# A change to a kernel

A Trainium2 kernel in Tile for eight cores. Each change is traced through the code before it is run; then its result is given, and at the end why.

## The inputs

From the reference program:

~~~python
D_MODEL = 1024
BATCH = 1
SEQ = 1024
DEPTH = 1
CHUNK = 64
D_MIX = D_MODEL
D_HGRN = D_MIX // 2
D_CONV = D_MIX - D_HGRN
HGRN_HEAD_DIM = 128
HGRN_HEADS = D_HGRN // HGRN_HEAD_DIM
CONV_WIDTH = 3
CONV_GROUPS = 8
EPS = 1e-6
IN_COLS = 4 * D_HGRN + 4 * D_CONV
kernel_name = "hgrn2_shortconv_parallel_hybrid"
_drawn_inputs = setup_float32
def setup_float32(seed: int = 0) -> dict:
    key = jax.random.key(0)
    ks = jax.random.split(key, 9)
    f32 = jnp.float32
    x = jax.random.normal(ks[0], (BATCH, SEQ, D_MODEL), f32)
    norm_gain = 1.0 + 0.02 * jax.random.normal(ks[1], (DEPTH, D_MODEL), f32)
    w_in = jax.random.normal(ks[2], (DEPTH, D_MODEL, IN_COLS), f32) * D_MODEL ** -0.5
    lb_logits = 1.0 + 0.1 * jax.random.normal(ks[3], (DEPTH + 1, D_HGRN), f32)
    conv_w = jax.random.normal(ks[4], (DEPTH, CONV_WIDTH, D_CONV), f32) * CONV_WIDTH ** -0.5
    hgrn_norm_gain = 1.0 + 0.02 * jax.random.normal(ks[5], (DEPTH, D_HGRN), f32)
    conv_norm_gain = 1.0 + 0.02 * jax.random.normal(ks[6], (DEPTH, D_CONV), f32)
    w_out = jax.random.normal(ks[7], (DEPTH, D_MIX, D_MODEL), f32) * D_MIX ** -0.5
    final_norm_gain = 1.0 + 0.02 * jax.random.normal(ks[8], (D_MODEL,), f32)
    return {"x": x, "norm_gain": norm_gain, "w_in": w_in, "lb_logits": lb_logits,
            "conv_w": conv_w, "hgrn_norm_gain": hgrn_norm_gain,
            "conv_norm_gain": conv_norm_gain, "w_out": w_out,
            "final_norm_gain": final_norm_gain}
def setup_float32(seed=0):
    import zlib
    import numpy as np
    out = dict(_drawn_inputs(seed))
    spreads = {}
    factors = {}
    for name, (base, spread) in spreads.items():
        noise = np.random.default_rng([zlib.crc32(name.encode()), seed]).standard_normal(out[name].shape)
        drawn = base * np.exp(spread * noise) if base else spread * noise
        out[name] = __import__('jax').numpy.asarray(drawn.astype(out[name].dtype))
    for name, factor in factors.items():
        out[name] = (out[name] * factor).astype(out[name].dtype)
    return out
def setup_inputs():
    return {k: jnp.asarray(v).astype(jnp.bfloat16) for k, v in setup_float32(0).items()}
~~~

## The kernel

This version passes the check below.

~~~python
import ml_dtypes
import numpy as np
import concourse.bass as bass
import concourse.tile as tile
from concourse import mybir
from concourse.kernels.custom_comms.operand import DstId, remote_transfer
from concourse.libnrt import (
    TRN2_NUM_CORES_PER_NODE,
    PhysicalAddress,
    get_dma_mask_from_physical,
    logical_to_physical_core_id,
)
NODE = TRN2_NUM_CORES_PER_NODE
FP = mybir.dt.float32
BF = mybir.dt.bfloat16
ACT = mybir.ActivationFunctionType
ALU = mybir.AluOpType
P = 128
T = 512
EPS = 1e-6
def input_shard_spec():
    heads = ("core_b", "hbm")
    return {
        "x": (None, "core_a", None),
        "lb_logits": (None, heads),
        "conv_w": (None, None, heads),
        "hgrn_norm_gain": (None, heads),
        "conv_norm_gain": (None, heads),
    }
def _peer(node, lg, rank):
    src = logical_to_physical_core_id(lg, node, trn_type="TRN2")
    dst = logical_to_physical_core_id(lg - lg % 8 + rank, node, trn_type="TRN2")
    pa = PhysicalAddress.from_phys(dst)
    return DstId(rid=pa.rid, pnc=pa.pnc), get_dma_mask_from_physical(src, dst)
def _pick(mask, taken, n):
    free = [e for e in range(16) if (mask & ~taken) >> e & 1][:n]
    assert len(free) == n
    return sum(1 << e for e in free)
def kernel(tc: tile.TileContext, ins: dict, outs: list) -> None:
    nc = tc.nc
    x = ins["x"][0]
    w_in = ins["w_in"][0]
    w_out = ins["w_out"][0]
    out = outs[0][0]
    eye = np.eye(P, dtype=np.float32)
    s = np.arange(P)
    tri = (s[:, None] <= s[None, :]).astype(np.float32)
    blk = (s[:, None] // 64 == s[None, :] // 64).astype(np.float32) / 64.0
    ctab = nc.inline_tensor(np.concatenate([eye, tri, blk], axis=1).astype(ml_dtypes.bfloat16), name="ctab")
    with (
        tc.sbuf_pool(name="sb", bufs=1) as sb,
        tc.psum_pool(name="ps", bufs=8) as ps,
    ):
        def bank(shape, dt=FP, name="bank"):
            return ps.tile(shape, dt, name=name, tag="bank")
        xt = []
        for m in range(4):
            xm = sb.tile([P, 1024], BF, name=f"x{m}")
            nc.sync.dma_start(out=xm[:], in_=x[m * P : (m + 1) * P, :])
            xt.append(xm)
        rows = sb.tile([16, P], BF, name="rows")
        cst = sb.tile([P, 384], BF, name="cst")
        warm = sb.tile([P, T], BF, name="warm")
        nc.vector.memset(rows[:], 0.0)
        nc.vector.memset(warm[:], 0.0)
        nc.scalar.dma_start(out=rows[0:8, :], in_=ins["norm_gain"][0].rearrange("(r c) -> r c", c=P))
        nc.scalar.dma_start(out=cst[:], in_=ctab[:, :])
        nc.scalar.dma_start(out=rows[10:12, :], in_=ins["lb_logits"][:, :])
        nc.gpsimd.dma_start(out=rows[8:9, :], in_=ins["hgrn_norm_gain"][:, :])
        nc.gpsimd.dma_start(out=rows[9:10, :], in_=ins["conv_norm_gain"][:, :])
        nc.gpsimd.dma_start(out=rows[12:15, :], in_=ins["conv_w"][0])
        ident = cst[:, 0:128]
        tri_m = cst[:, 128:256]
        blkones = cst[:, 256:384]
        pid = nc.sync.partition_id()
        h_s = pid % 4
        col = dict(q=0, f=1, i=2, za=3, u=4, b=5, c=6, zb=7)
        order = ["f", "za", "i", "u", "q", "c", "b", "zb"]
        w_v = w_in.rearrange("(k p) c -> p k c", p=P)
        W = {}
        for g in order:
            wg = sb.tile([P, 8, P], BF, name=f"w_{g}")
            nc.sync.dma_start(out=wg[:], in_=w_v[:, :, bass.ds(h_s * P + col[g] * 512, P)])
            W[g] = wg
        wo = sb.tile([P, 8, 1024], BF, name="wo")
        for q4 in range(2):
            nc.sync.dma_start(
                out=wo[:, 4 * q4 : 4 * q4 + 4, :],
                in_=w_out[512 * q4 : 512 * (q4 + 1), :].rearrange("(k p) d -> p k d", p=P),
            )
        xr = sb.tile([P, 1024], BF, name="xr")
        nc.sync.dma_start(out=xr[:], in_=x[bass.ds(h_s * P, P), :])
        fg = sb.tile([P, 1024], BF, name="fg")
        nc.sync.dma_start(out=fg[:], in_=ins["final_norm_gain"][None, :].to_broadcast([P, 1024]))
        hh = sb.tile([P, 8, 2], BF, name="hh")
        s_in = sb.tile([P, P], BF, name="s_in")
        mix_in = [sb.tile([P, 4, P], BF, name=f"mix_in{i}") for i in range(2)]
        rb = sb.tile([P, 8, 1024], BF, name="rb")
        coll = tc.collective(
            replica_groups=[list(range(8))],
            shared_outs=[hh[:], s_in[:], mix_in[0][:], mix_in[1][:], rb[:]],
            sems=11,
        )
        cc = coll.__enter__()
        sem_x, sem_s = cc.sems[:2]
        sem_m = cc.sems[2:4]
        sem_o = [None] + list(cc.sems[4:])
        def arms():
            for arm in tc.SwitchCoreId([mybir.EngineType.Pool], n=4 * NODE):
                yield arm.node_id_4 & 1, arm.logical, arm.logical % 8
        zero = sb.tile([P, P], BF, name="zero")
        nc.gpsimd.memset(zero[:], 0.0)
        ones = sb.tile([P, P], BF, name="ones")
        nc.vector.memset(ones[:], 1.0 / P)
        nhalf = sb.tile([P, 1], FP, name="nhalf")
        nc.gpsimd.memset(nhalf[:], -0.5)
        epst = sb.tile([P, 1], FP, name="epst")
        nc.vector.memset(epst[:], EPS)
        reset = sb.tile([P, 2, P], BF, name="reset")
        nc.vector.memset(reset[:], 1.0)
        nc.vector.memset(reset[:, :, 0:1], 0.0)
        sc = sb.tile([P, 4, P], BF, name="sc")
        nc.vector.memset(sc[:], 0.0)
        par = sb.tile([P, 16], FP, name="par")
        lbd = sb.tile([P, 4], FP, name="lbd")
        nfb = sb.tile([P, 1], FP, name="nfb")
        gain_a, gain_b = par[:, 8:9], par[:, 9:10]
        fa, fb = lbd[:, 2:3], lbd[:, 3:4]
        cw = par[:, 12:15]
        hT = sb.tile([P, 8, T], BF, name="hT")
        ss = sb.tile([P, 8], FP, name="ss")
        rs = sb.tile([P, 4], FP, name="rs")
        diag = [sb.tile([P, P], BF, name=f"diag{m}") for m in range(4)]
        junk = [sb.tile([P, 1024], BF, name=f"junk{m}") for m in range(4)]
        hx = sb.tile([P, 8, 2], BF, name="hx")
        E = mybir.EngineType
        ms = tc.manual_schedule(engines={E.Activation, E.PE, E.DVE})
        ms.__enter__()
        nc.scalar.preload_act_table_set("silu_and_others")
        wb = bank([P, T])
        for _ in range(9):
            nc.tensor.matmul(wb[:], warm[:, 0:P], warm[:], start=True, stop=True)
        def stat(m):
            nc.scalar.activation(junk[m][:, 0:512], xt[m][:, 0:512], ACT.Square, accum_out=ss[:, m : m + 1])
            nc.vector.scalar_tensor_tensor(
                junk[m][:, 512:], xt[m][:, 512:], 1.0, xt[m][:, 512:], ALU.mult, ALU.mult, accum_out=ss[:, m + 4 : m + 5])
            c = ss[:, m : m + 1]
            nc.vector.tensor_scalar(c, c, ss[:, m + 4 : m + 5], 1024 * EPS, ALU.add, ALU.add)
            nc.gpsimd.tensor_tensor(rs[:, m : m + 1], c, nhalf[:], ALU.pow)
        def mkdiag(m):
            nc.vector.tensor_scalar(diag[m][:], ident, rs[:, m : m + 1], 32.0, ALU.mult, ALU.mult)
        stat(0)
        stat(1)
        mkdiag(0)
        stat(2)
        mkdiag(1)
        stat(3)
        mkdiag(2)
        pp = bank([P, 16], BF)
        def trans(pair):
            tp = [bank([P, 2, 256]) for _ in range(4)]
            for mm in range(2):
                m = pair * 2 + mm
                for k in range(8):
                    nc.tensor.matmul(
                        tp[k // 2][:, k % 2, mm * P : (mm + 1) * P], xt[m][:, k * P : (k + 1) * P], diag[m][:],
                        start=True, stop=True)
            return tp
        def evac_dve(pair, tp, j):
            sl = slice(pair * 256, (pair + 1) * 256)
            nc.vector.tensor_tensor(
                hT[:, 2 * j : 2 * j + 2, sl], tp[j][:], par[:, 2 * j : 2 * j + 2].unsqueeze(2).to_broadcast([P, 2, 256]), ALU.mult)
        def evac_act(pair, tp, j):
            sl = slice(pair * 256, (pair + 1) * 256)
            for i in range(2):
                k = 2 * j + i
                nc.scalar.activation(hT[:, k, sl], tp[j][:, i, :], ACT.Copy, scale=par[:, k : k + 1])
        th = sb.tile([P, T], FP, name="th")
        lf = sb.tile([P, T], FP, name="lf")
        kk = sb.tile([P, T], FP, name="kk")
        b = sb.tile([P, 4, P], FP, name="b")
        be = sb.tile([P, 4, P], FP, name="be")
        enb = sb.tile([P, T], FP, name="enb")
        eb = sb.tile([P, 4, P], FP, name="eb")
        kinv = sb.tile([P, T], BF, name="kinv")
        flat = lambda ap: ap.rearrange("p a c -> p (a c)")
        tp0 = trans(0)
        nc.tensor.transpose(pp[:], rows[:], cst[0:16, 0:16])
        nc.vector.tensor_copy(par[:], pp[:])
        evac_dve(0, tp0, 0)
        evac_act(0, tp0, 2)
        mkdiag(3)
        evac_dve(0, tp0, 1)
        evac_act(0, tp0, 3)
        tp1 = trans(1)
        evac_dve(1, tp1, 0)
        evac_act(1, tp1, 2)
        evac_dve(1, tp1, 1)
        evac_act(1, tp1, 3)
        nc.vector.tensor_sub(lbd[:, 0:1], par[:, 10:11], par[:, 11:12])
        nc.scalar.activation(lbd[:, 1:2], lbd[:, 0:1], ACT.Tanh, scale=0.5)
        nc.vector.tensor_scalar(lbd[:, 2:3], lbd[:, 1:2], 0.25, 0.75, ALU.mult, ALU.add)
        nc.vector.tensor_scalar(lbd[:, 3:4], lbd[:, 1:2], -0.25, 0.25, ALU.mult, ALU.add)
        nc.vector.tensor_scalar(nfb[:], fb, -1.0, None, ALU.mult)
        nc.vector.tensor_copy(hx[:], hT[:, :, 510:512])
        for node, lg, r in arms():
            dst, mask = _peer(node, lg, r ^ 4)
            cc.remote_dma_fused([remote_transfer(
                dst_ids=[dst], dma_engine_mask=_pick(mask, 0, 4), remote_sem=sem_x.sem,
                src=flat(hx[:]) if r < 4 else zero[:, 0:16], dst=flat(hh[:]))])
        cc.wait_inc(sem_x, 4, acquire=[hh[:]])
        f_ps = [bank([P, 256]) for _ in range(2)]
        korder = [0, 1, 4, 5, 2, 3, 6, 7]
        for hf in range(2):
            sl = slice(hf * 256, (hf + 1) * 256)
            for k in korder:
                nc.tensor.matmul(f_ps[hf][:], W["f"][:, k, :], hT[:, k, sl], start=(k == 0), stop=(k == 7))
            nc.scalar.activation(th[:, sl], f_ps[hf][:], ACT.Tanh, scale=0.5)
        def proj_k(acc, g, ks, rhs):
            for k in ks:
                nc.tensor.matmul(acc, W[g][:, k, :], rhs(k), start=(k == 0), stop=(k == 7))
        def full(k):
            return hT[:, k, :]
        za_p = bank([P, T])
        proj_k(za_p[:], "za", range(8), full)
        sz_a = sb.tile([P, T], BF, name="sz_a")
        nc.scalar.activation(sz_a[:], za_p[:], ACT.Silu)
        nc.scalar.preload_act_table_set("natural_log_exp_and_others")
        halves = [(slice(h * 256, (h + 1) * 256), slice(2 * h, 2 * h + 2)) for h in range(2)]
        for sl, s2 in halves:
            nc.scalar.activation(lf[:, sl], th[:, sl], ACT.Ln, bias=fa, scale=fb)
            nc.vector.tensor_scalar(kk[:, sl], th[:, sl], nfb[:], fb, ALU.mult, ALU.add)
        v_ps = bank([P, 4, P])
        for m in range(4):
            for k in range(8):
                nc.tensor.matmul(v_ps[:, m, :], hT[:, k, m * P : (m + 1) * P], W["i"][:, k, :], start=(k == 0), stop=(k == 7))
        u_p = bank([P, T])
        proj_k(u_p[:], "u", range(8), full)
        for sl, s2 in halves:
            nc.vector.tensor_tensor_scan(flat(b[:, s2, :]), flat(reset[:]), lf[:, sl], 0.0, ALU.mult, ALU.add)
            nc.vector.tensor_tensor(be[:, s2, :], b[:, s2, :], b[:, s2, 63:64].to_broadcast([P, 2, P]), ALU.subtract)
        for sl, s2 in halves:
            nc.scalar.activation(enb[:, sl], flat(be[:, s2, :]), ACT.Exp, scale=-1.0)
            nc.vector.tensor_mul(kinv[:, sl], kk[:, sl], enb[:, sl])
        nc.scalar.activation(flat(eb[:]), flat(be[:]), ACT.Exp)
        e63 = sb.tile([P, 4], FP, name="e63")
        nc.scalar.activation(e63[:], b[:, :, 63], ACT.Exp)
        v = sb.tile([P, 4, P], BF, name="v")
        nc.scalar.copy(v[:], v_ps[:])
        q_ps = bank([P, T])
        proj_k(q_ps[:], "q", range(4), full)
        kT_ps = bank([P, 4, P], BF)
        for m in range(4):
            nc.tensor.transpose(kT_ps[:, m, :], kinv[:, m * P : (m + 1) * P], ident)
        proj_k(q_ps[:], "q", range(4, 8), full)
        kT = sb.tile([P, 4, P], BF, name="kT")
        nc.scalar.copy(kT[:], kT_ps[:])
        us = sb.tile([P, T + 2], BF, name="us")
        nc.scalar.copy(us[:, 2:], u_p[:])
        G = sb.tile([P, 4], FP, name="G")
        nc.vector.tensor_mul(G[:, 0:3], eb[:, 0:3, 127], e63[:, 1:4])
        pf = sb.tile([P, 4], FP, name="pf")
        nc.vector.tensor_copy(pf[:, 0:1], e63[:, 0:1])
        for m in range(1, 4):
            nc.vector.tensor_mul(pf[:, m : m + 1], pf[:, m - 1 : m], G[:, m - 1 : m])
        qd = sb.tile([P, 4, P], BF, name="qd")
        nc.vector.tensor_mul(flat(qd[:]), q_ps[:], flat(eb[:]))
        qf = sb.tile([P, 4, P], BF, name="qf")
        nc.gpsimd.tensor_tensor(qf[:], qd[:], pf[:].unsqueeze(2).to_broadcast([P, 4, P]), ALU.mult)
        up = bank([P, 4, P])
        for m in range(4):
            nc.tensor.matmul(up[:, m, :], kT[:, m, :], v[:, m, :], start=True, stop=True)
        c_p = bank([P, T])
        proj_k(c_p[:], "c", range(4), full)
        X = [None]
        t0 = sb.tile([P, P], FP, name="t0")
        nc.vector.tensor_copy(t0[:], up[:, 0, :])
        tcur = t0[:]
        for m in range(3):
            xm = sb.tile([P, P], BF, name=f"X{m + 1}")
            tn = sb.tile([P, P], FP, name=f"t{m + 1}")
            nc.vector.scalar_tensor_tensor(tn[:], tcur, G[:, m : m + 1], up[:, m + 1, :], ALU.mult, ALU.add)
            nc.scalar.activation(xm[:], tcur, ACT.Copy, scale=G[:, m : m + 1])
            X.append(xm)
            tcur = tn[:]
        s_end = sb.tile([P, P], BF, name="s_end")
        nc.vector.tensor_scalar(s_end[:], tcur, eb[:, 3, 127:128], None, ALU.mult)
        for node, lg, r in arms():
            dst, mask = _peer(node, lg, r ^ 4)
            cc.remote_dma_fused([remote_transfer(
                dst_ids=[dst], dma_engine_mask=_pick(mask, 0, 8), remote_sem=sem_s.sem,
                src=s_end[:] if r < 4 else zero[:], dst=s_in[:])])
        cc.wait_inc(sem_s, 8, acquire=[s_in[:]])
        sc_ps = bank([P, 4, P])
        for m in range(4):
            nc.tensor.matmul(sc_ps[0:64, m, :], kinv[:, m * P : m * P + 64], qd[:, m, :], start=True, stop=True)
            nc.tensor.matmul(sc_ps[64:128, m, 64:], kinv[:, m * P + 64 : (m + 1) * P], qd[:, m, 64:], start=True, stop=True)
        nc.vector.tensor_tensor(sc[0:64, :, :], sc_ps[0:64, :, :], tri_m[0:64, :].unsqueeze(1).to_broadcast([64, 4, P]), ALU.mult)
        nc.vector.tensor_tensor(
            sc[64:128, :, 64:], sc_ps[64:128, :, 64:], tri_m[64:128, 64:].unsqueeze(1).to_broadcast([64, 4, 64]), ALU.mult)
        proj_k(c_p[:], "c", range(4, 8), full)
        hal = bank([P, 2, 2])
        for gi, g in enumerate(("u", "c")):
            for k in range(8):
                nc.tensor.matmul(hal[:, gi, :], W[g][:, k, :], hh[:, k, :], start=(k == 0), stop=(k == 7))
        cu = sb.tile([P, T + 2], BF, name="cu")
        nc.vector.tensor_mul(cu[:, 2:], c_p[:], us[:, 2:])
        nc.vector.tensor_copy(us[:, 0:2], hal[:, 0, :])
        nc.vector.tensor_mul(cu[:, 0:2], hal[:, 1, :], us[:, 0:2])
        y1 = sb.tile([P, T], FP, name="y1")
        nc.scalar.activation(y1[:], cu[:, 0:T], ACT.Copy, scale=cw[:, 0:1])
        y2 = sb.tile([P, T], FP, name="y2")
        nc.vector.scalar_tensor_tensor(y2[:], cu[:, 1 : T + 1], cw[:, 1:2], y1[:], ALU.mult, ALU.add)
        y3 = sb.tile([P, T], FP, name="y3")
        nc.vector.scalar_tensor_tensor(y3[:], cu[:, 2 : T + 2], cw[:, 2:3], y2[:], ALU.mult, ALU.add)
        b_p = bank([P, T])
        proj_k(b_p[:], "b", range(4), full)
        o_ps = bank([P, T])
        for m in range(4):
            nc.tensor.matmul(o_ps[:, m * P : (m + 1) * P], v[:, m, :], sc[:, m, :], start=(m == 0), stop=False, skip_group_check=True)
        for m in range(1, 4):
            nc.tensor.matmul(o_ps[:, m * P : (m + 1) * P], X[m][:], qd[:, m, :], start=False, stop=False, skip_group_check=True)
        proj_k(b_p[:], "b", range(4, 8), full)
        nc.tensor.matmul(o_ps[:], s_in[:], flat(qf[:]), start=False, stop=True, skip_group_check=True)
        yb = sb.tile([P, T], BF, name="yb")
        nc.vector.tensor_mul(yb[:], b_p[:], y3[:])
        sq_a = sb.tile([P, T], BF, name="sq_a")
        nc.scalar.activation(sq_a[:], o_ps[:], ACT.Square)
        sq_b = sb.tile([P, T], BF, name="sq_b")
        nc.vector.tensor_mul(sq_b[:], yb[:], yb[:])
        ms_p = [bank([P, T]) for _ in range(2)]
        zb_p = [bank([P, 256]) for _ in range(2)]
        def proj_zb(hf, ks):
            for k in ks:
                nc.tensor.matmul(
                    zb_p[hf][:], W["zb"][:, k, :], hT[:, k, hf * 256 : (hf + 1) * 256], start=(k == 0), stop=(k == 7))
        proj_zb(0, range(4))
        nc.tensor.matmul(ms_p[0][:], ones[:], sq_a[:], start=True, stop=True)
        proj_zb(0, range(4, 8))
        nc.tensor.matmul(ms_p[1][:], blkones, sq_b[:], start=True, stop=True)
        proj_zb(1, range(8))
        rn = [sb.tile([P, T], FP, name=f"rn{ab}") for ab in range(2)]
        on = [sb.tile([P, T], BF, name=f"on{ab}") for ab in range(2)]
        sz_b = sb.tile([P, T], BF, name="sz_b")
        mix = [sb.tile([P, T], BF, name=f"mix{h}") for h in range(2)]
        def send_mix(ab):
            for node, lg, r in arms():
                tr, taken = [], 0
                for j in range(4):
                    dst, mask = _peer(node, lg, (r & 4) + j)
                    m = _pick(mask, taken, 4)
                    taken |= m
                    tr.append(remote_transfer(
                        dst_ids=[dst], dma_engine_mask=m, remote_sem=sem_m[ab].sem,
                        src=mix[ab][:, j * P : (j + 1) * P], dst=mix_in[ab][:, r & 3, :]))
                cc.remote_dma_fused(tr)
        for ab in range(2):
            nc.scalar.activation(rn[ab][:], ms_p[ab][:], ACT.Ln, bias=epst[:])
            nc.scalar.activation(rn[ab][:], rn[ab][:], ACT.Exp, scale=-0.5)
            nc.vector.scalar_tensor_tensor(
                on[ab][:], (yb if ab else o_ps)[:], gain_b if ab else gain_a, rn[ab][:], ALU.mult, ALU.mult)
            if ab == 0:
                nc.vector.tensor_mul(mix[0][:], on[0][:], sz_a[:])
                send_mix(0)
        nc.scalar.preload_act_table_set("silu_and_others")
        for hf in range(2):
            sl = slice(hf * 256, (hf + 1) * 256)
            nc.scalar.activation(sz_b[:, sl], zb_p[hf][:], ACT.Silu)
            nc.vector.tensor_mul(mix[1][:, sl], on[1][:, sl], sz_b[:, sl])
        send_mix(1)
        nc.scalar.preload_act_table_set("natural_log_exp_and_others")
        for ab in range(2):
            cc.wait_inc(sem_m[ab], 16, acquire=[mix_in[ab][:]])
        y = [sb.tile([P, 512], FP, name=f"y{n}") for n in range(2)]
        yss = sb.tile([P, 4], FP, name="yss")
        yj = sb.tile([P, 1024], BF, name="yj")
        yo = sb.tile([P, 1024], BF, name="yo")
        acc = [bank([P, 512]), bank([P, 512])]
        cols = [slice(n * 512, (n + 1) * 512) for n in range(2)]
        for n in range(2):
            nc.tensor.matmul(acc[n][:], ident, xr[:, cols[n]], start=True, stop=False)
        for n in range(2):
            for h in range(4):
                nc.tensor.matmul(acc[n][:], mix_in[0][:, h, :], wo[:, h, cols[n]], start=False, stop=False)
        for n in range(2):
            for h in range(4):
                nc.tensor.matmul(acc[n][:], mix_in[1][:, h, :], wo[:, 4 + h, cols[n]], start=False, stop=(h == 3))
            nc.scalar.activation(yj[:, cols[n]], acc[n][:], ACT.Square, accum_out=yss[:, n : n + 1])
            if n == 0:
                nc.vector.tensor_scalar(yss[:, 2:3], yss[:, 0:1], 1.0 / 1024, EPS, ALU.mult, ALU.add)
            nc.vector.tensor_tensor(y[n][:], acc[n][:], fg[:, cols[n]], ALU.mult)
        nc.scalar.activation(yss[:, 3:4], yss[:, 1:2], ACT.Ln, scale=1.0 / 1024, bias=yss[:, 2:3])
        nc.scalar.activation(yss[:, 3:4], yss[:, 3:4], ACT.Exp, scale=-0.5)
        nc.scalar.activation(yo[:, cols[0]], y[0][:], ACT.Copy, scale=yss[:, 3:4])
        nc.vector.tensor_scalar(yo[:, cols[1]], y[1][:], yss[:, 3:4], None, ALU.mult)
        ms.__exit__(None, None, None)
        for node, lg, r in arms():
            if r == 0:
                for k in range(1, 8):
                    cc.wait_inc(sem_o[k], 16 if k < 4 else 8, acquire=[rb[:, k, :]])
            else:
                dst, mask = _peer(node, lg, 0)
                n = 16 if r < 4 else 8
                cc.remote_dma_fused([remote_transfer(
                    dst_ids=[dst], dma_engine_mask=_pick(mask, 0, n), remote_sem=sem_o[r].sem, src=yo[:], dst=rb[:, r, :])])
        coll.__exit__(None, None, None)
        nc.sync.dma_start(out=out[0:P, :], in_=yo[:], cond=(pid == 0))
        for k in range(1, 8):
            nc.sync.dma_start(out=out[k * P : (k + 1) * P, :], in_=rb[:, k, :], cond=(pid == 0))
~~~

## The check

Each version is built for the chip and then run in the instruction-level simulator with its race detector on. The run must end, and the outputs must be finite and agree with the reference within bounds. A version can fail by a data race, a semaphore race, a deadlock, NaN or inf, wrong values, a read of memory that it has not written, or a refusal by the build. The simulator fills memory that was never written with NaN and refuses most reads of bytes that still belong to an earlier tile. Tile gives a tile its slot at its first write; tiles of one tag take their slots in the order in which the code first writes them, while other ready work may be reordered; a deadlock over slots is found when the kernel is built.

## Change 1, to the kernel above

~~~diff
--- before.py
+++ after.py
@@ -44,7 +44,7 @@
     out = outs[0][0]
     eye = np.eye(P, dtype=np.float32)
     s = np.arange(P)
-    tri = (s[:, None] <= s[None, :]).astype(np.float32)
+    tri = (s[:, None] % 64 <= s[None, :64]).astype(np.float32)
     blk = (s[:, None] // 64 == s[None, :] // 64).astype(np.float32) / 64.0
     ctab = nc.inline_tensor(np.concatenate([eye, tri, blk], axis=1).astype(ml_dtypes.bfloat16), name="ctab")
     with (
@@ -59,7 +59,7 @@
             nc.sync.dma_start(out=xm[:], in_=x[m * P : (m + 1) * P, :])
             xt.append(xm)
         rows = sb.tile([16, P], BF, name="rows")
-        cst = sb.tile([P, 384], BF, name="cst")
+        cst = sb.tile([P, 320], BF, name="cst")
         warm = sb.tile([P, T], BF, name="warm")
         nc.vector.memset(rows[:], 0.0)
         nc.vector.memset(warm[:], 0.0)
@@ -70,12 +70,12 @@
         nc.gpsimd.dma_start(out=rows[9:10, :], in_=ins["conv_norm_gain"][:, :])
         nc.gpsimd.dma_start(out=rows[12:15, :], in_=ins["conv_w"][0])
         ident = cst[:, 0:128]
-        tri_m = cst[:, 128:256]
-        blkones = cst[:, 256:384]
+        tri2 = cst[:, 128:192]
+        blkones = cst[:, 192:320]
         pid = nc.sync.partition_id()
         h_s = pid % 4
         col = dict(q=0, f=1, i=2, za=3, u=4, b=5, c=6, zb=7)
-        order = ["f", "za", "i", "u", "q", "c", "b", "zb"]
+        order = ["f", "za", "i", "q", "u", "c", "b", "zb"]
         w_v = w_in.rearrange("(k p) c -> p k c", p=P)
         W = {}
         for g in order:
@@ -119,8 +119,8 @@
         reset = sb.tile([P, 2, P], BF, name="reset")
         nc.vector.memset(reset[:], 1.0)
         nc.vector.memset(reset[:, :, 0:1], 0.0)
-        sc = sb.tile([P, 4, P], BF, name="sc")
-        nc.vector.memset(sc[:], 0.0)
+        sd = sb.tile([P, 4, 64], BF, name="sd")
+        sf = sb.tile([64, 4, 64], BF, name="sf")
         par = sb.tile([P, 16], FP, name="par")
         lbd = sb.tile([P, 4], FP, name="lbd")
         nfb = sb.tile([P, 1], FP, name="nfb")
@@ -221,8 +221,11 @@
                 nc.tensor.matmul(acc, W[g][:, k, :], rhs(k), start=(k == 0), stop=(k == 7))
         def full(k):
             return hT[:, k, :]
-        za_p = bank([P, T])
-        proj_k(za_p[:], "za", range(8), full)
+        def proj(g):
+            acc = bank([P, T])
+            proj_k(acc[:], g, range(8), full)
+            return acc
+        za_p = proj("za")
         sz_a = sb.tile([P, T], BF, name="sz_a")
         nc.scalar.activation(sz_a[:], za_p[:], ACT.Silu)
         nc.scalar.preload_act_table_set("natural_log_exp_and_others")
@@ -234,8 +237,9 @@
         for m in range(4):
             for k in range(8):
                 nc.tensor.matmul(v_ps[:, m, :], hT[:, k, m * P : (m + 1) * P], W["i"][:, k, :], start=(k == 0), stop=(k == 7))
-        u_p = bank([P, T])
-        proj_k(u_p[:], "u", range(8), full)
+        v = sb.tile([P, 4, P], BF, name="v")
+        nc.scalar.copy(v[:], v_ps[:])
+        q_ps = proj("q")
         for sl, s2 in halves:
             nc.vector.tensor_tensor_scan(flat(b[:, s2, :]), flat(reset[:]), lf[:, sl], 0.0, ALU.mult, ALU.add)
             nc.vector.tensor_tensor(be[:, s2, :], b[:, s2, :], b[:, s2, 63:64].to_broadcast([P, 2, P]), ALU.subtract)
@@ -245,33 +249,23 @@
         nc.scalar.activation(flat(eb[:]), flat(be[:]), ACT.Exp)
         e63 = sb.tile([P, 4], FP, name="e63")
         nc.scalar.activation(e63[:], b[:, :, 63], ACT.Exp)
-        v = sb.tile([P, 4, P], BF, name="v")
-        nc.scalar.copy(v[:], v_ps[:])
-        q_ps = bank([P, T])
-        proj_k(q_ps[:], "q", range(4), full)
+        u_p = bank([P, T])
+        proj_k(u_p[:], "u", range(4), full)
         kT_ps = bank([P, 4, P], BF)
         for m in range(4):
             nc.tensor.transpose(kT_ps[:, m, :], kinv[:, m * P : (m + 1) * P], ident)
-        proj_k(q_ps[:], "q", range(4, 8), full)
+        proj_k(u_p[:], "u", range(4, 8), full)
         kT = sb.tile([P, 4, P], BF, name="kT")
         nc.scalar.copy(kT[:], kT_ps[:])
         us = sb.tile([P, T + 2], BF, name="us")
         nc.scalar.copy(us[:, 2:], u_p[:])
+        qd = sb.tile([P, 4, P], BF, name="qd")
+        nc.vector.tensor_mul(flat(qd[:]), q_ps[:], flat(eb[:]))
         G = sb.tile([P, 4], FP, name="G")
         nc.vector.tensor_mul(G[:, 0:3], eb[:, 0:3, 127], e63[:, 1:4])
-        pf = sb.tile([P, 4], FP, name="pf")
-        nc.vector.tensor_copy(pf[:, 0:1], e63[:, 0:1])
-        for m in range(1, 4):
-            nc.vector.tensor_mul(pf[:, m : m + 1], pf[:, m - 1 : m], G[:, m - 1 : m])
-        qd = sb.tile([P, 4, P], BF, name="qd")
-        nc.vector.tensor_mul(flat(qd[:]), q_ps[:], flat(eb[:]))
-        qf = sb.tile([P, 4, P], BF, name="qf")
-        nc.gpsimd.tensor_tensor(qf[:], qd[:], pf[:].unsqueeze(2).to_broadcast([P, 4, P]), ALU.mult)
         up = bank([P, 4, P])
         for m in range(4):
             nc.tensor.matmul(up[:, m, :], kT[:, m, :], v[:, m, :], start=True, stop=True)
-        c_p = bank([P, T])
-        proj_k(c_p[:], "c", range(4), full)
         X = [None]
         t0 = sb.tile([P, P], FP, name="t0")
         nc.vector.tensor_copy(t0[:], up[:, 0, :])
@@ -291,41 +285,53 @@
                 dst_ids=[dst], dma_engine_mask=_pick(mask, 0, 8), remote_sem=sem_s.sem,
                 src=s_end[:] if r < 4 else zero[:], dst=s_in[:])])
         cc.wait_inc(sem_s, 8, acquire=[s_in[:]])
-        sc_ps = bank([P, 4, P])
-        for m in range(4):
-            nc.tensor.matmul(sc_ps[0:64, m, :], kinv[:, m * P : m * P + 64], qd[:, m, :], start=True, stop=True)
-            nc.tensor.matmul(sc_ps[64:128, m, 64:], kinv[:, m * P + 64 : (m + 1) * P], qd[:, m, 64:], start=True, stop=True)
-        nc.vector.tensor_tensor(sc[0:64, :, :], sc_ps[0:64, :, :], tri_m[0:64, :].unsqueeze(1).to_broadcast([64, 4, P]), ALU.mult)
-        nc.vector.tensor_tensor(
-            sc[64:128, :, 64:], sc_ps[64:128, :, 64:], tri_m[64:128, 64:].unsqueeze(1).to_broadcast([64, 4, 64]), ALU.mult)
-        proj_k(c_p[:], "c", range(4, 8), full)
+        sd_ps = bank([P, 4, 64])
+        sf_ps = bank([64, 4, 64])
+        for m in range(4):
+            lo, hi = kinv[:, m * P : m * P + 64], kinv[:, m * P + 64 : (m + 1) * P]
+            nc.tensor.matmul(sd_ps[0:64, m, :], lo, qd[:, m, 0:64], start=True, stop=True)
+            nc.tensor.matmul(sd_ps[64:128, m, :], hi, qd[:, m, 64:], start=True, stop=True)
+            nc.tensor.matmul(sf_ps[:, m, :], lo, qd[:, m, 64:], start=True, stop=True)
+        nc.vector.tensor_tensor(sd[:], sd_ps[:], tri2.unsqueeze(1).to_broadcast([P, 4, 64]), ALU.mult)
+        nc.scalar.copy(sf[:], sf_ps[:])
+        pf = sb.tile([P, 4], FP, name="pf")
+        nc.vector.tensor_copy(pf[:, 0:1], e63[:, 0:1])
+        for m in range(1, 4):
+            nc.vector.tensor_mul(pf[:, m : m + 1], pf[:, m - 1 : m], G[:, m - 1 : m])
+        qf = sb.tile([P, 4, P], BF, name="qf")
+        nc.gpsimd.tensor_tensor(qf[:], qd[:], pf[:].unsqueeze(2).to_broadcast([P, 4, P]), ALU.mult)
         hal = bank([P, 2, 2])
         for gi, g in enumerate(("u", "c")):
             for k in range(8):
                 nc.tensor.matmul(hal[:, gi, :], W[g][:, k, :], hh[:, k, :], start=(k == 0), stop=(k == 7))
+        c_p = proj("c")
         cu = sb.tile([P, T + 2], BF, name="cu")
-        nc.vector.tensor_mul(cu[:, 2:], c_p[:], us[:, 2:])
         nc.vector.tensor_copy(us[:, 0:2], hal[:, 0, :])
         nc.vector.tensor_mul(cu[:, 0:2], hal[:, 1, :], us[:, 0:2])
+        nc.vector.tensor_mul(cu[:, 2:], c_p[:], us[:, 2:])
         y1 = sb.tile([P, T], FP, name="y1")
-        nc.scalar.activation(y1[:], cu[:, 0:T], ACT.Copy, scale=cw[:, 0:1])
+        nc.vector.tensor_scalar(y1[:], cu[:, 0:T], cw[:, 0:1], None, ALU.mult)
         y2 = sb.tile([P, T], FP, name="y2")
         nc.vector.scalar_tensor_tensor(y2[:], cu[:, 1 : T + 1], cw[:, 1:2], y1[:], ALU.mult, ALU.add)
         y3 = sb.tile([P, T], FP, name="y3")
         nc.vector.scalar_tensor_tensor(y3[:], cu[:, 2 : T + 2], cw[:, 2:3], y2[:], ALU.mult, ALU.add)
+        o_ps = bank([P, T])
+        om = lambda lo, hi: o_ps[:, lo:hi]
+        for m in range(4):
+            c0 = m * P
+            nc.tensor.matmul(om(c0, c0 + 64), v[0:64, m, :], sd[0:64, m, :], start=(m == 0), stop=False, skip_group_check=True)
+            nc.tensor.matmul(om(c0 + 64, c0 + P), v[64:128, m, :], sd[64:128, m, :], start=False, stop=False, skip_group_check=True)
+            nc.tensor.matmul(om(c0 + 64, c0 + P), v[0:64, m, :], sf[:, m, :], start=False, stop=False, skip_group_check=True)
+        for m in range(1, 4):
+            nc.tensor.matmul(om(m * P, (m + 1) * P), X[m][:], qd[:, m, :], start=False, stop=False, skip_group_check=True)
         b_p = bank([P, T])
         proj_k(b_p[:], "b", range(4), full)
-        o_ps = bank([P, T])
-        for m in range(4):
-            nc.tensor.matmul(o_ps[:, m * P : (m + 1) * P], v[:, m, :], sc[:, m, :], start=(m == 0), stop=False, skip_group_check=True)
-        for m in range(1, 4):
-            nc.tensor.matmul(o_ps[:, m * P : (m + 1) * P], X[m][:], qd[:, m, :], start=False, stop=False, skip_group_check=True)
+        nc.tensor.matmul(o_ps[:], s_in[:], flat(qf[:]), start=False, stop=True, skip_group_check=True)
         proj_k(b_p[:], "b", range(4, 8), full)
-        nc.tensor.matmul(o_ps[:], s_in[:], flat(qf[:]), start=False, stop=True, skip_group_check=True)
+        sq_a = sb.tile([P, T], BF, name="sq_a")
+        nc.scalar.activation(sq_a[:], o_ps[:], ACT.Square)
         yb = sb.tile([P, T], BF, name="yb")
         nc.vector.tensor_mul(yb[:], b_p[:], y3[:])
-        sq_a = sb.tile([P, T], BF, name="sq_a")
-        nc.scalar.activation(sq_a[:], o_ps[:], ACT.Square)
         sq_b = sb.tile([P, T], BF, name="sq_b")
         nc.vector.tensor_mul(sq_b[:], yb[:], yb[:])
         ms_p = [bank([P, T]) for _ in range(2)]
@@ -334,9 +340,8 @@
             for k in ks:
                 nc.tensor.matmul(
                     zb_p[hf][:], W["zb"][:, k, :], hT[:, k, hf * 256 : (hf + 1) * 256], start=(k == 0), stop=(k == 7))
-        proj_zb(0, range(4))
         nc.tensor.matmul(ms_p[0][:], ones[:], sq_a[:], start=True, stop=True)
-        proj_zb(0, range(4, 8))
+        proj_zb(0, range(8))
         nc.tensor.matmul(ms_p[1][:], blkones, sq_b[:], start=True, stop=True)
         proj_zb(1, range(8))
         rn = [sb.tile([P, T], FP, name=f"rn{ab}") for ab in range(2)]
@@ -357,11 +362,10 @@
         for ab in range(2):
             nc.scalar.activation(rn[ab][:], ms_p[ab][:], ACT.Ln, bias=epst[:])
             nc.scalar.activation(rn[ab][:], rn[ab][:], ACT.Exp, scale=-0.5)
-            nc.vector.scalar_tensor_tensor(
-                on[ab][:], (yb if ab else o_ps)[:], gain_b if ab else gain_a, rn[ab][:], ALU.mult, ALU.mult)
-            if ab == 0:
-                nc.vector.tensor_mul(mix[0][:], on[0][:], sz_a[:])
-                send_mix(0)
+        nc.vector.scalar_tensor_tensor(on[0][:], o_ps[:], gain_a, sz_a[:], ALU.mult, ALU.mult)
+        nc.vector.tensor_mul(mix[0][:], on[0][:], rn[0][:])
+        send_mix(0)
+        nc.vector.scalar_tensor_tensor(on[1][:], yb[:], gain_b, rn[1][:], ALU.mult, ALU.mult)
         nc.scalar.preload_act_table_set("silu_and_others")
         for hf in range(2):
             sl = slice(hf * 256, (hf + 1) * 256)
~~~

### Trace

1. The diff, hunk by hunk.
- `tri` becomes a [128, 64] mask; `cst` shrinks to 320 columns, with `tri2` at 128:192 and `blkones` at 192:320.
- `order` swaps the loads of `W["q"]` and `W["u"]`.
- `sc` [128,4,128] and its memset go; `sd` [128,4,64] and `sf` [64,4,64] arrive.
- `proj(g)` allocates a bank and projects; `za_p` uses it.
- The copy of `v` moves up; `q_ps` is projected before `u_p`, and `u_p` now surrounds the transposes.
- `qd` precedes `G`; `pf` and `qf` move after the scores.
- `sc_ps` splits into `sd_ps` and `sf_ps`, both of tag "bank".
- `c_p` moves after `hal`; `cu[:, 2:]` moves after the halo columns; `y1` goes to VectorE.
- `o_ps` is built by 12 matmuls with K=64, three `X` matmuls and the `s_in` matmul.
- `sq_a` precedes `yb`; `proj_zb(0)` is one run; the gating product is regrouped.

2. Does the constant table fit? `s[:, None] % 64` is [128,1] and `s[None, :64]` is [1,64], so `tri` is [128,64]. The concatenation has 128+64+128 = 320 columns, the width of `cst`. `ident` and `cst[0:16, 0:16]` keep their place.

3. Do the masks cover the causal triangle? `sd` row 5 keeps columns 5..63, and row 69 (69 % 64 = 5) keeps local columns 5..63, which are times 69..127. `sf` pairs sources 0..63 with times 64..127, all causal, so a plain copy is right. The omitted block, sources 64..127 with times 0..63, is zero in the old form. The values agree.

4. Is every byte of the new tiles written? For m = 0, 1, 2 and 3, `sd_ps[0:64, m, :]` and `sd_ps[64:128, m, :]` cover all rows and 64 columns; `sf_ps[:, m, :]` covers 64 rows. `sd` and `sf` are then written whole. The lost memset of `sc` leaves no gap. `sd` takes 512 bytes per partition and `sf` 512, against 1024 for `sc`, so space does not grow.

5. Are the score matmuls legal together? All have K=128. Their outputs start at partition 0 or 64, so they differ in column tile, and within `sd_ps` they use different quadrants. The Trainium skill's PSUM page lets different column tiles reach one bank on disjoint partitions. The `sf_ps` matmul has its own bank.

6. Can the eight "bank" slots jam? In first-write order: `wb` 1, `tp0` 2-5, `pp` 6, `tp1` 7-10, `f_ps` 11-12, `za_p` 13, `v_ps` 14, `q_ps` 15, `u_p` 16, `kT_ps` 17, `up` 18, `sd_ps` 19, `sf_ps` 20, `hal` 21, `c_p` 22, `o_ps` 23, `b_p` 24, `ms_p[0]` 25, `zb_p[0]` 26, `ms_p[1]` 27, `zb_p[1]` 28, `acc` 29-30. For each it is enough that the one eight earlier, and all before that one, are free: for 19 up to `f_ps[0]` (Tanh), for 22 up to `v_ps` (the early `v` copy), for 23 up to `q_ps` (the `qd` product), for 25 up to `kT_ps` (copied), for 26 up to `up` (read through `tn`), for 28 up to `sf_ps` (copied), for 29 up to `hal`, for 30 up to `c_p`. Every such reader stands earlier in the code and waits on no later matmul. No cycle.

7. Does the new order on each engine close a cycle? VectorE reads `hal` before `c_p`, the order in which TensorE makes them. `hal` needs `hh`, whose send comes from `hx`, much earlier. `pf` has `e63` and `G` ready, and `qf` follows on GpSimd from SBUF operands. The `s_end` send needs `up`, `G` and `eb`, none of which needs `s_in`. The semaphore amounts, 4, 8 and 16, are untouched.

8. Are the moved reads fed? `y1` reads `cu[:, 0:512]` after both writes of `cu`; its scalar `cw[:, 0:1]` is fp32 from `par`. `on[0]` is o·gain·silu(za), then times `rn[0]`: the same product. Both `rn` come before `send_mix(0)` in code, and neither depends on it. `sd` takes one PSUM operand and one SBUF operand.

9. The `o_ps` accumulation. At m = 0:
`om(c0, c0 + 64), v[0:64, m, :], sd[0:64, m, :]` writes columns 0..63 with operands on partitions 0..63;
`om(c0 + 64, c0 + P), v[64:128, m, :], sd[64:128, m, :]` writes columns 64..127 with operands on partitions 64..127;
`v[0:64, m, :], sf[:, m, :]` returns to columns 64..127 from partitions 0..63.
All write partitions 0..127 of one bank: 512 fp32 columns are 2 KiB. As for flags, the first matmul clears the bits of the whole bank; columns 64..127 are overwritten, then added to. At m = 2 the columns are 256..319 and 320..383, disjoint from the rest; at m = 3 they are 384..447 and 448..511. Arithmetically the sums are right.

10. May these matmuls run together? The row tile follows the operands' start partition, so the first sits at row 0 and the second at row 64, both with K=64. The TensorE page says that matmuls on distinct row groups run concurrently, a few ns apart. The PSUM page says that different row tiles cannot access one bank at the same time and that software must keep them apart: it reports a collision error at 4 or more fp32 columns. Here there are 64, in all four quadrants of the same bank.

11. Does some line order them? All three issue on TensorE back to back. Tile orders two TensorE instructions by queue order only, which is named as insufficient across row tiles in one bank. No other engine's result lies between them: `sd` is written by one VectorE instruction and `sf` by one copy, both before use. Issue order, and even completion in order, does not stop overlapping writes. The pattern alternates row 0, row 64, row 0 for four trips. The old form used `v[:, m, :]` and `sc[:, m, :]` with K=128, so it had one row tile only.

12. The remainder: the `X` matmuls and the `s_in` matmul have K=128; `sq_a` reads after the last of them. `ms_p` and `zb_p` are in separate banks.

13. Weighing: space, slots, values and semaphores close. The one fault found is the pair of row tiles writing the bank of `o_ps` with nothing between them, a PSUM bank conflict, present on every trip. Whether the detector models two writes of one engine is not visible in the code; if it does not, the arithmetic of step 9 would pass. The forecast is a bank conflict at the second `o_ps` matmul.

Verdict before the run: it fails with a data race (chance of passing: 38 in 100).

### Result

The version failed with a data race.

~~~text
concourse.bass_interp.WorkerRaceCondition: Worker process crashed during simulation: 4 (exit code 1), 8 (exit code 1)
Worker 4 raised bass_rust.PsumBankConflict: PSUM bank conflict (core 3): PE WRITE(bank_1503) and the earlier PE WRITE(bank_1503) both use PSUM bank 2, partitions 0-31, and nothing orders them: the earlier instruction is PE instruction #318 and engine PE is only synchronized with PE instructions through #266. PSUM collision: two Tensor Engine matmuls from different row tiles (stationary operands at SBUF partitions 0 and 64, tiling mode 64x128) write the same PSUM bank quadrant (partitions 0-127 and 0-127) without ordering. The PE array runs different row tiles of one tiling mode concurrently; o [cut]
Prior Instruction I-1504 :  PE Matmult wait:S[DVE_88]>=44 out=[dt.float32@bank_1503_set:[[512, 128], [1, 64]]] in=[dt.bfloat16@sd_163_set:[[256, 64], [1, 64]], dt.bfloat16@v_865_set:[[512, 64], [1, 128]]] start_tensor_calc=True stop_tensor_calc=False tile_size=(64, 128) tile_position=(0, 0) ldweights=False  layer=timed_kernel
Current Instruction I-1505 :  PE Matmult out=[dt.float32@bank_1503_set+64:[[512, 128], [1, 64]]] in=[dt.bfloat16@sd_163_set+16384:[[256, 64], [1, 64]], dt.bfloat16@v_865_set+32768:[[512, 64], [1, 128]]] start_tensor_calc=False stop_tensor_calc=False tile_size=(64, 128) tile_position=(64, 0) ldweights=False  layer=timed_kernel
Prior Instruction Traceback:
File "kernel.py", line 322, in kernel
nc.tensor.matmul(om(c0, c0 + 64), v[0:64, m, :], sd[0:64, m, :], start=(m == 0), stop=False, skip_group_check=True)
Current Instruction Traceback:
File "kernel.py", line 323, in kernel
~~~

## Trying a fix

Steps 9 to 11 found it: the detector names I-1504 (line 322, row tile 0) and I-1505 (line 323, row tile 64), both writing `bank_1503`, the bank of `o_ps`, for all 128 partitions. PE instruction #318 is unordered, since engine PE is synchronized only through #266.

~~~diff
--- before.py
+++ after.py
@@ -121,5 +121,6 @@
         nc.vector.memset(reset[:, :, 0:1], 0.0)
         sd = sb.tile([P, 4, 64], BF, name="sd")
-        sf = sb.tile([64, 4, 64], BF, name="sf")
+        nc.vector.memset(sd[64:128, :, :], 0.0)
+        sf = sb.tile([P, 4, 64], BF, name="sf")
         par = sb.tile([P, 16], FP, name="par")
         lbd = sb.tile([P, 4], FP, name="lbd")
@@ -293,6 +294,7 @@
             nc.tensor.matmul(sd_ps[64:128, m, :], hi, qd[:, m, 64:], start=True, stop=True)
             nc.tensor.matmul(sf_ps[:, m, :], lo, qd[:, m, 64:], start=True, stop=True)
-        nc.vector.tensor_tensor(sd[:], sd_ps[:], tri2.unsqueeze(1).to_broadcast([P, 4, 64]), ALU.mult)
-        nc.scalar.copy(sf[:], sf_ps[:])
+        nc.vector.tensor_tensor(sd[0:64, :, :], sd_ps[0:64, :, :], tri2[0:64, :].unsqueeze(1).to_broadcast([64, 4, 64]), ALU.mult)
+        nc.vector.tensor_tensor(sf[64:128, :, :], sd_ps[64:128, :, :], tri2[64:128, :].unsqueeze(1).to_broadcast([64, 4, 64]), ALU.mult)
+        nc.scalar.copy(sf[0:64, :, :], sf_ps[:])
         pf = sb.tile([P, 4], FP, name="pf")
         nc.vector.tensor_copy(pf[:, 0:1], e63[:, 0:1])
@@ -320,7 +322,6 @@
         for m in range(4):
             c0 = m * P
-            nc.tensor.matmul(om(c0, c0 + 64), v[0:64, m, :], sd[0:64, m, :], start=(m == 0), stop=False, skip_group_check=True)
-            nc.tensor.matmul(om(c0 + 64, c0 + P), v[64:128, m, :], sd[64:128, m, :], start=False, stop=False, skip_group_check=True)
-            nc.tensor.matmul(om(c0 + 64, c0 + P), v[0:64, m, :], sf[:, m, :], start=False, stop=False, skip_group_check=True)
+            nc.tensor.matmul(om(c0, c0 + 64), v[:, m, :], sd[:, m, :], start=(m == 0), stop=False, skip_group_check=True)
+            nc.tensor.matmul(om(c0 + 64, c0 + P), v[:, m, :], sf[:, m, :], start=False, stop=False, skip_group_check=True)
         for m in range(1, 4):
             nc.tensor.matmul(om(m * P, (m + 1) * P), X[m][:], qd[:, m, :], start=False, stop=False, skip_group_check=True)
~~~

Every write of `o_ps` now has K=128, so no two row tiles meet in its bank. `sf` holds the full block above the masked one, and the zeroed half of `sd` adds nothing, so the sums stand. Space grows by nothing, as a tile reserves all partitions, and the bank order is unchanged. The remaining risk is a fault after the scores that the first stop hid, for example in the reordered tail; the trace found none. Chance of passing: 90 in 100.

The patched version passed the check.

The run confirms that the bank conflict is gone and that no other fault stood behind it under this check; the patched version was not run on a chip. The patch cures the fault: the two row tiles no longer exist. It gives up the K=64 split, with a zeroed half of `sd` multiplied again and two masking products for one. The 64-column mask, `sd_ps`, `sf_ps` and the reordering stay.

## Why change 1 failed

The rule is in the Trainium skill's PSUM page: different row tiles may not access one bank at the same time, and software must order them. Before the change, K=128 in every `o_ps` matmul left only one row tile.

A chip would be harmed: that page reports the collision error, status 1004, at 4 or more fp32 columns; here there are 64. This kernel on a chip: not run.

The trace in hindsight. Steps 9 to 11 decided it and hold. The doubt in step 13, whether "the detector models two writes of one engine", is settled: it does, for two row tiles of one tiling mode in one PSUM bank quadrant.

The patched version keeps the 320-column table, the bank order, the moved projections and the regrouped gating, and it passed the check with them. Step 5's column-tile pair in `sd_ps` also stayed and passed. The masks of step 3 are kept too, with the omitted block now written as zeros in the lower half of `sd`.

To carry over. When a change makes matmuls of different row tiles, for example halves of a contraction at partitions 0 and 64, write the same quadrant of one PSUM bank, check whether anything beyond TensorE queue order separates them; disjoint columns of the bank do not.
